# A change to a kernel

A Trainium2 kernel in Tile. Each change is traced through the code before it is run; then its result is given, and at the end why.

## The inputs

From the reference program:

~~~python
D_MODEL = 1024
BATCH = 1
SEQ = 1024
DEPTH = 2
NORM_EPS = 1e-6
N_MOD = 6
Q_BLOCK = 128
NEG_INF = -1e30
SSD_HEADS = 16
SSD_HEAD_DIM = 64
SSD_INNER = SSD_HEADS * SSD_HEAD_DIM
SSD_STATE = 128
SSD_GROUPS = 2
SSD_CONV = 4
SSD_CONV_CH = SSD_INNER + 2 * SSD_GROUPS * SSD_STATE
SSD_CHUNK = 128
MLA_HEADS = 8
MLA_Q_RANK = 384
MLA_KV_RANK = 256
MLA_NOPE = 64
MLA_ROPE = 32
MLA_V = 64
ROPE_THETA = 10000.0
GLA_HEADS = 4
GLA_DK = 128
GLA_DV = 256
GLA_GATE_RANK = 16
GLA_GATE_NORM = 16.0
GLA_CHUNK = 64
NSA_HEADS = 8
NSA_GROUPS = 2
NSA_HEAD_DIM = 64
NSA_CMP_BLOCK = 32
NSA_CMP_STRIDE = 16
NSA_CMP_HIDDEN = 256
NSA_SEL_BLOCK = 64
NSA_N_SEL = 16
NSA_WINDOW = 512
NSA_FORCE = 1e4
FFN_HIDDEN = -(-8 * D_MODEL // (3 * 256)) * 256
L0_SIZES = (SSD_INNER, SSD_CONV_CH, SSD_HEADS, MLA_Q_RANK, MLA_KV_RANK, MLA_ROPE)
L0_IN = sum(L0_SIZES)
L0_CAT = SSD_INNER + MLA_HEADS * MLA_V
L1_IN = sum(L1_SIZES)
L1_CAT = GLA_HEADS * GLA_DV + NSA_HEADS * NSA_HEAD_DIM
~~~

The reference program's inputs, by name, type and shape:

~~~text
x: float32 [1, 1024, 1024]
c: float32 [1, 1024]
positions: int32 [1, 1024]
l0_ada_w: float32 [1024, 6144]
l0_ada_b: float32 [6144]
l0_mix_pre_g: float32 [1024]
l0_mix_post_g: float32 [1024]
l0_w_in: float32 [1024, 3248]
l0_conv_w: float32 [4, 1536]
l0_conv_b: float32 [1536]
l0_dt_bias: float32 [16]
l0_a_log: float32 [16]
l0_d_skip: float32 [16]
l0_ssm_norm_g: float32 [1024]
l0_q_a_norm_g: float32 [384]
l0_w_q_b: float32 [384, 768]
l0_kv_a_norm_g: float32 [256]
l0_w_kv_b: float32 [256, 1024]
l0_w_out: float32 [1536, 1024]
l0_ffn_pre_g: float32 [1024]
l0_ffn_post_g: float32 [1024]
l0_w_gate: float32 [1024, 2816]
l0_w_up: float32 [1024, 2816]
l0_w_down: float32 [2816, 1024]
l1_ada_w: float32 [1024, 6144]
l1_ada_b: float32 [6144]
l1_mix_pre_g: float32 [1024]
l1_mix_post_g: float32 [1024]
l1_w_in: float32 [1024, 4392]
l1_w_gk2: float32 [16, 512]
l1_b_gk: float32 [512]
l1_gla_norm_g: float32 [256]
l1_cmp_pos: float32 [32, 64]
l1_cmp_k_w1: float32 [2048, 256]
l1_cmp_k_w2: float32 [256, 64]
l1_cmp_v_w1: float32 [2048, 256]
l1_cmp_v_w2: float32 [256, 64]
l1_w_out: float32 [1536, 1024]
l1_ffn_pre_g: float32 [1024]
l1_ffn_post_g: float32 [1024]
l1_w_gate: float32 [1024, 2816]
l1_w_up: float32 [1024, 2816]
l1_w_down: float32 [2816, 1024]
~~~

## The kernel

This version passes the check below. Parts that the changes do not touch are left out, as marked.

~~~python
import math
from contextlib import ExitStack
from itertools import islice
import numpy as np
import concourse.bass as bass
import concourse.tile as tile
from concourse import mybir
from concourse.masks import make_identity
F32 = mybir.dt.float32
F32R = mybir.dt.float32r
BF16 = mybir.dt.bfloat16
I32 = mybir.dt.int32
# ... lines 13 to 17 left out
P = 128
T = 1024
# ... lines 20 to 36 left out
class Trunk:
    def __init__(self, tc, I, O, dbg=None):
        self.tc, self.nc, self.I, self.O = tc, tc.nc, I, O
# ... lines 40 to 42 left out
        self.bg = []
        self.mod = {}
    def nm(self, s):
        self.n += 1
        return f"{s}_{self.n}"
    def pool(self, es, name, bufs=1, space=None, side=None):
        kw = {}
        if space is not None:
            kw["space"] = space
        if side is not None:
            kw["side"] = side
        if space is None or space is PSUM:
            kw["reuse_waits"] = "tile"
        return es.enter_context(self.tc.tile_pool(name=self.nm(name), bufs=bufs, **kw))
    def t(self, pool, shape, tag, dtype=F32, bufs=None):
        kw = {} if bufs is None else {"bufs": bufs}
        return pool.tile(list(shape), dtype, name=self.nm(tag), tag=tag, **kw)
# ... lines 60 to 73 left out
    def load_raw(self, src, width=1024):
        raw = self.t(self.rawp, [P, 1024], "raw", bufs=2)
        self.nc.sync.dma_start(raw[:, :width], src)
        return raw[:, :width]
    def split_w(self, pool, src, width=1024, tag="w", bufs=None, gains=None):
        nc = self.nc
        self.pump()
        raw = self.load_raw(src, width)
        hi = self.t(pool, [P, width], tag + "hi", F32R, bufs)
        lo = self.t(pool, [P, width], tag + "lo", F32R, bufs)
        if gains is None:
            nc.scalar.activation(hi, raw, AF.Copy)
            nc.vector.tensor_tensor(lo, raw, hi.bitcast(F32), op=ALU.subtract)
        else:
            w = width // len(gains)
            for i, g in enumerate(gains):
                c = slice(i * w, (i + 1) * w)
                nc.scalar.activation(hi[:, c], raw[:, c], AF.Copy, scale=g)
                nc.vector.scalar_tensor_tensor(lo[:, c], raw[:, c], g, hi[:, c].bitcast(F32), op0=ALU.mult,
                                               op1=ALU.subtract)
        return hi, lo
    def split(self, hi, lo, v, eng=None):
        self.nc.scalar.activation(hi, v, AF.Copy)
        (eng or self.nc.vector).tensor_tensor(lo, v, hi.bitcast(F32), op=ALU.subtract)
    def rstd(self, ss, n, inv_d, bufs=8):
# ... lines 99 to 103 left out
    def sumsq(self, x):
        ss = self.t(self.small, [P, 1], "ss", bufs=4)
        self.nc.scalar.activation(self.t(self.ring, [P, D], "junk", BF16, bufs=1), x, AF.Square, accum_out=ss)
# ... lines 107 to 115 left out
    def merge(*streams):
        live = [[0.0, total, gen] for total, gen in streams]
        while live:
            s = min(live, key=lambda v: v[0] / v[1])
            c = next(s[2], None)
# ... lines 121 to 128 left out
    def pump(self):
        while self.bg:
            if next(self.bg[0], self) is not self:
                return
            self.bg.pop(0)
    def drain(self):
        while self.bg:
# ... lines 136 to 140 left out
    def setup(self, es):
        nc, I = self.nc, self.I
        self.const = self.pool(es, "const")
        self.small = self.pool(es, "small")
        self.rawp = self.pool(es, "raw")
        self.dram = self.pool(es, "scratch", space=DRAM)
# ... lines 147 to 172 left out
    def setup_gains(self):
        nc, I, c = self.nc, self.I, self.const
        self.adab = []
        self.gains = {}
        for l in range(2):
            b = self.t(c, [P, 6 * KD], f"adab{l}")
            nc.sync.dma_start(b, I[f"l{l}_ada_bc"])
            self.adab.append(b)
            for s in ("mix", "ffn"):
                g = self.t(c, [P, KD], f"g{l}{s}")
                nc.sync.dma_start(g, I[f"l{l}_{s}_pre_g"])
                self.gains[l, s] = g
    def load_ada(self, src):
        raw = self.t(self.ring, [P, 1024], "ada", bufs=1)
        self.nc.sync.dma_start(raw, src)
        return raw
    def ada_acc(self, l, j, acc):
# ... lines 190 to 192 left out
        raw = load(0)
        for k in range(KD):
            yield 0.0
            if k == 0:
                nc.vector.tensor_scalar(acc, raw, self.cs[:, 0:1], None, op0=ALU.mult)
            else:
                nc.vector.scalar_tensor_tensor(acc, raw, self.cs[:, k:k + 1], acc, op0=ALU.mult, op1=ALU.add)
            if k + 1 < KD:
                raw = load(k + 1)
# ... lines 202 to 229 left out
    def ada_later(self, l, j, key):
        acc = self.t(self.ring, [P, 1024], "adaacc", bufs=1)
        yield from self.ada_acc(l, j, acc)
        sub = "mix" if j < 3 else "ffn"
        if j % 3 == 2:
            self.mod[key] = yield from self.ada_gate(l, j, acc, f"l{l}_{sub}_post_g")
# ... lines 236 to 240 left out
    def slab(self, n, dtype=F32R):
        return self.t(self.slabs, [P, 4, 512], f"slab{n % 8}", dtype)
    def hT_blocks(self, n):
        q = [(self.slab(n + 2 * k), self.slab(n + 2 * k + 1)) for k in range(2)]
# ... lines 245 to 248 left out
    def first_h(self, pool, hT):
        nc, I = self.nc, self.I
# ... lines 251 to 276 left out
        self.w0 = self.split_w(self.ring, I["l0_w_in"][0])
# ... lines 278 to 332 left out
    def store_x(self, xt, i, last=False):
        if last:
            self.nc.sync.dma_start(self.O["o"][i * P:(i + 1) * P, :], xt)
        else:
            d = self.t(self.dram, [P, D], f"x{i}", bufs=2)
            self.nc.sync.dma_start(d, xt)
            self.x[i] = d
    def dense_t(self, w, hT, half, ps, cols=slice(0, 512)):
        hi, lo = w
        for k in range(KD):
            self.mm3(ps, hi[:, k * P:(k + 1) * P], lo[:, k * P:(k + 1) * P],
# ... lines 344 to 346 left out
    def chunk(self, name, n, hT, each, after=None, bank=None, late=False, w=None, order=(0, 1)):
        if w is None:
            w = self.split_w(self.ring, self.I[name][n])
# ... lines 350 to 369 left out
    def side_by_side(self, *gens):
        live = list(gens)
        while live:
            live = [g for g in live if self.half(g)]
    def rope_tables(self, pool, tmp):
        nc, I = self.nc, self.I
# ... lines 376 to 386 left out
        nc.vector.tensor_scalar(k, k, magic, None, op0=ALU.subtract)
# ... lines 388 to 405 left out
    def softplus_parts(self, pool, x, shape, tag, bufs=2):
# ... lines 407 to 412 left out
        nc.vector.scalar_tensor_tensor(e, u, -1.0, e, op0=ALU.add, op1=ALU.subtract)
        nc.scalar.activation(u, u, AF.Ln)
        nc.vector.tensor_tensor(u, u, e, op=ALU.subtract)
# ... lines 416 to 421 left out
    def to_cat(self, dram, j, a):
        self.nc.sync.dma_start(dram[:, :, j, :].rearrange("t p c -> p t c"), a.rearrange("p (t c) -> p t c", c=P))
    def dt_chain(self, keep, tmp, dtT):
        nc, I, S = self.nc, self.I, self.S
# ... lines 426 to 449 left out
        S["csT"] = self.t(self.dram, [16, T], "csT")
        nc.sync.dma_start(S["csT"], csT)
    def mixer0_ssd(self, hT, keep):
        nc, I, S = self.nc, self.I, self.S
        S["xbc"] = self.t(self.dram, [NT, P, XBC_N, P], "xbc")
        S["z"] = self.t(self.dram, [NT, P, Z_N, P], "zs")
        S["y"] = self.t(self.dram, [NT, P, 8, P], "yraw")
        S["kpe"] = self.t(self.dram, [64, T], "kpe")
        kvh, kvl = S["kv"] = self.t(keep, [P, 2, T], "kvhi", F32R), self.t(keep, [P, 2, T], "kvlo", F32R)
        with ExitStack() as e:
# ... lines 460 to 498 left out
            def latent():
                sq = []
                for j in range(2):
                    sq.append(self.t(tmp, [P, T], "ca", bufs=3))
                    def each(h, hs, ps):
                        nc.scalar.activation(sq[j][:, hs], ps, AF.Square)
                        nc.scalar.activation(kvh[:, j, hs], ps, AF.Copy, scale=gkv[:, j:j + 1])
                        nc.vector.scalar_tensor_tensor(kvl[:, j, hs], ps, gkv[:, j:j + 1], kvh[:, j, hs].bitcast(F32),
                                                       op0=ALU.mult, op1=ALU.subtract)
# ... lines 508 to 514 left out
    def ssd_tile(self, pool, c):
# ... lines 516 to 539 left out
        for g in range(2):
            hs = slice(g * 8, g * 8 + 8)
            csb = self.t(pool, [P, 8, P], "csb", bufs=2)
            csbs.append(csb)
            nc.sync.dma_start(csb, S["csT"][g * 8:g * 8 + 8, c * P:(c + 1) * P].partition_broadcast(P))
            m = self.t(pool, [P, 8, P], "lm", bufs=2)
            ms.append(m)
            for h in range(8):
                nc.vector.tensor_scalar(m[:, h, :], csb[:, h, :], cs[:, g * 8 + h:g * 8 + h + 1], 0.0,
                                        op0=ALU.subtract, op1=ALU.min)
            nc.scalar.activation(m, m, AF.Exp)
            nc.vector.tensor_tensor(m, m, bcast(cbm[:, g, :], 1, 8), op=ALU.mult)
            nc.vector.tensor_tensor(dec[:, hs], csb[:, :, P - 1], cs[:, hs], op=ALU.subtract)
# ... lines 553 to 606 left out
    def mixer0_latent(self, hT, keep):
        nc, I, S = self.nc, self.I, self.S
# ... lines 609 to 611 left out
        with ExitStack() as e:
# ... lines 613 to 615 left out
            def dense():
                sq = []
                for j in range(3):
                    sq.append(self.t(tmp, [P, T], "sq", bufs=3))
                    def each(h, hs, ps):
                        nc.scalar.activation(sq[j][:, hs], ps, AF.Square)
                        nc.scalar.activation(qh[:, j, hs], ps, AF.Copy, scale=gq[:, j:j + 1])
                        nc.vector.scalar_tensor_tensor(ql[:, j, hs], ps, gq[:, j:j + 1], qh[:, j, hs].bitcast(F32),
                                                       op0=ALU.mult, op1=ALU.subtract)
# ... lines 625 to 639 left out
        nc, I, S = self.nc, self.I, self.S
# ... lines 641 to 666 left out
    def mla_pair(self, pool, p):
        nc, I, S = self.nc, self.I, self.S
# ... lines 669 to 681 left out
        for j in range(2):
# ... lines 683 to 694 left out
            qs.append((th, tl))
        o = self.t(pool, [P, T], "oT", bufs=1)
        for i in range(NT):
# ... lines 698 to 700 left out
            for j in range(2):
# ... lines 702 to 711 left out
                pts.append(self.p_transpose(pool, pm, i + 1))
# ... lines 713 to 749 left out
    def out_early(self, pool, wpool, l, gain, gated=False):
# ... lines 751 to 755 left out
        def pair(n, i, q):
            ct = self.t(pool, [P, 4, P], "cat", bufs=2)
            if gated and n == 0:
                z = self.t(pool, [P, 4, P], "catz", bufs=1)
                nc.sync.dma_start(ct, S["y"][i][:, 4 * q:4 * q + 4, :])
                nc.sync.dma_start(z, S["z"][i][:, 4 * q:4 * q + 4, :])
                nc.gpsimd.tensor_tensor(ct, ct, z, op=ALU.mult)
                nc.sync.dma_start(S["cat"][i][:, 4 * q:4 * q + 4, :], ct)
                nc.scalar.activation(z, ct, AF.Square)
                nc.gpsimd.tensor_tensor(z[:, 0:2, :], z[:, 0:2, :], z[:, 2:4, :], op=ALU.add)
                zs = self.t(pool, [P, P], "zsum", bufs=2)
                nc.gpsimd.tensor_tensor(zs, z[:, 0, :], z[:, 1, :], op=ALU.add)
            else:
                zs = None
                nc.sync.dma_start(ct, S["cat"][i][:, 4 * q:4 * q + 4, :])
            hi = self.t(pool, [P, 4, P], "cathi", F32R, bufs=2)
            lo = self.t(pool, [P, 4, P], "catlo", F32R, bufs=2)
            self.split(hi, lo, ct)
            return hi, lo, zs
        steps = [(n, i, q) for n in range(2) for i in range(NT) for q in range(2)]
        nxt = pair(*steps[0])
        for k, (n, i, q) in enumerate(steps):
            if i == q == 0:
                w = [self.split_w(wpool, self.I[f"l{l}_w_outA"][n, j], tag=f"wa{j}",
                                  gains=[g[:, 2 * j:2 * j + 1], g[:, 2 * j + 1:2 * j + 2]]) for j in range(4)]
            (hi, lo, zs), nxt = nxt, pair(*steps[k + 1]) if k + 1 < len(steps) else None
            if q == 0 or gated:
                ps = self.cx()
            for kk in range(4):
                wh, wl = w[2 * q + kk // 2]
                cs = HALVES[kk % 2]
                self.mm3(ps, hi[:, kk, :], lo[:, kk, :], wh[:, cs], wl[:, cs], kk == 0 and (q == 0 or gated),
                         kk == 3 and (q == 1 or gated))
                if kk == 1:
                    yield 1.3
            if zs is not None:
                pr = self.sm()
                nc.tensor.matmul(pr[:, 0:1], zs, self.ones[:, 0:1], start=True, stop=True)
                ss = self.t(self.small, [P, 1], "ss1", bufs=2)
                nc.vector.tensor_copy(ss, pr[:, 0:1])
                nc.gpsimd.tensor_copy(rs[:, i, q:q + 1], self.rstd(ss, 1, 1.0 / 512))
            if q == 0:
                y = self.t(pool, [P, 512], "yst", bufs=2)
                if gated:
                    nc.scalar.activation(y, ps, AF.Copy, scale=rs[:, i, 0:1])
            else:
                if gated:
                    nc.vector.scalar_tensor_tensor(y, ps, rs[:, i, 1:2], y, op0=ALU.mult, op1=ALU.add)
                else:
                    nc.scalar.copy(y, ps)
                nc.sync.dma_start(S["ypart"][i][:, HALVES[n]], y)
            yield 1.3
        self.wb = [self.split_w(wpool, self.I[f"l{l}_w_outB"][k], tag=f"wa{k}") for k in range(4)]
    def mix_cat(self, i):
        ct = self.t(self.mixp[0], [P, 4, P], "mcat", bufs=2)
        self.nc.sync.dma_start(ct, self.S["cat"][i][:, 8:12, :])
        return ct
    def mix_in(self, i):
        nc, S = self.nc, self.S
        near, far = self.mixp
        ct = self.mixc.pop(0)
        y = self.t(near, [P, D], "my0", bufs=1) if i % 3 == 0 else self.t(far, [P, D], "my1", bufs=2)
        nc.sync.dma_start(y, S["ypart"][i])
        pool = far if i % 2 else near
        hi = self.t(pool, [P, 4, P], "mhi", F32R, bufs=1)
        lo = self.t(pool, [P, 4, P], "mlo", F32R, bufs=1)
        self.split(hi, lo, ct, nc.gpsimd)
        return hi, lo, y
    def first_mix(self, pool):
        self.mixp = [pool, None]
        self.mixc = [self.mix_cat(0), self.mix_cat(1)]
        self.mix0 = self.mix_in(0)
    def mix_tiles(self, pool, gate, a, s, F, B):
        nc, S = self.nc, self.S
        xn = {}
        self.mixp[1] = pool
        for i in range(NT + 2):
            if i < NT:
                hi, lo, y = self.mix_in(i) if i else self.mix0
                if i + 2 < NT:
                    self.mixc.append(self.mix_cat(i + 2))
                xn[i] = y
                ps = self.big()
                self.natural(ps, [(hi[:, k, :], lo[:, k, :]) for k in range(4)], self.wb)
                nc.vector.tensor_tensor(y, y, ps, op=ALU.add)
                xt = self.postnorm(pool, y, i, gate)
                self.store_x(xt, i)
                self.normalise(xt, y)
            if i >= 2:
                self.to_blocks(xn.pop(i - 2), i - 2, a, s, F, B)
            yield
    def natural(self, ps, lhs, rhs):
        n = len(lhs)
        for k, ((hi, lo), (wh, wl)) in enumerate(zip(lhs, rhs)):
            for l, r in ((hi, wh), (hi, wl), (lo, wh)):
                for ms in HALVES:
# ... lines 852 to 886 stand in the diff
        blk = lambda: self.t(blkp, [P, 512], "blk", bufs=10)
        B = [(self.slab(2 * q), self.slab(2 * q + 1)) for q in range(2)]
        f12, f21, f11, f22 = (self.slab(k, F32) for k in range(4, 8))
        F = [[f11, f12], [f21, f22]]
        mixpool = self.pool(ew, "wout", side=far)
        mix = self.mix_tiles(mixpool, m[f"gate_m{l}"], m[f"af{l}"], m[f"sf{l}"], F, B)
        names = ("gate", "up")
        def product(ps, w, c, b, start):
            for k in range(4):
                cs = slice(c * 512 + k * P, c * 512 + (k + 1) * P)
                self.mm3(ps, w[0][:, cs], w[1][:, cs], b[0][:, k, :], b[1][:, k, :], start and k == 0, k == 3, True)
        turns, user = [0], {}
        extra = {}
        def place(n):
            return n % 3 if n < 6 else (n - 6) % 4
        def wtile():
            n = turns[0]
            turns[0] += 1
            if place(n) < 3:
                return self.t(self.ring, [P, 1024], "whi", F32R), self.t(self.ring, [P, 1024], "wlo", F32R)
            s = self.slab(7).rearrange("p k c -> p (k c)")
            return s[:, :1024], s[:, 1024:]
        def wpair(w, cols, src, eng=None):
            hi, lo = w[0][:, cols], w[1][:, cols]
            nc.scalar.activation(hi, src, AF.Copy)
            (eng or nc.vector).tensor_tensor(lo, src, hi.bitcast(F32), op=ALU.subtract)
        FIRST, SECOND, BOTH = slice(0, 512), slice(512, 1024), slice(0, 1024)
# ... lines 914 to 920 stand in the diff
            nc.sync.dma_start(r, src)
            raws[mt, pm, which] = r
        def prep(mt, pm, j):
            w = wtile()
            a, b = raws.get((mt, pm, "a")), raws.get((mt, pm, "b"))
            if j == "h":
                wpair(w, BOTH, raws[mt, pm, "h"])
            elif j == 0:
                wpair(w, BOTH, a)
            elif j == 1:
                s = a[:, FIRST]
                tt(s, s, b[:, FIRST], op=ALU.subtract)
                wpair(w, SECOND, s)
                tt(s, b[:, SECOND], s, op=ALU.subtract)
                wpair(w, FIRST, s)
                tt(a[:, SECOND], a[:, SECOND], s, op=ALU.subtract)
                tt(b[:, FIRST], b[:, FIRST], b[:, SECOND], op=ALU.add)
            elif j == 2:
                wpair(w, BOTH, b)
            else:
                wpair(w, FIRST, a[:, SECOND])
            return w
        ublk, cblk = {}, {}
        def first(mt, pm, w):
            ps = self.cx()
            product(ps, w, 0, B[0], True)
            u = blk()
            nc.scalar.copy(u, ps)
            return ps, u
        def second(mt, pm, w, ps):
            product(ps, w, 1, B[1], False)
            if mt == 0:
                c = cblk[pm] = blk()
                nc.scalar.activation(c, ps, AF.Silu)
            else:
                tt(cblk[pm], cblk[pm], ps, op=ALU.mult)
                nc.sync.dma_start(hid[0, pm], cblk.pop(pm) if pm < self.HEADS else cblk[pm])
        for _ in range(6):
            next(mix)
        for pm in range(2):
            ws, ps = [], []
            for mt in range(2):
                w = self.t(self.ring, [P, 1024], "whi", F32R), self.t(self.ring, [P, 1024], "wlo", F32R)
                wpair(w, BOTH, self.load_raw(I[f"l{l}_w_{names[mt]}"][2 * pm]))
                ws.append(w)
            for mt in range(2):
                p, u = first(mt, pm, ws[mt])
                nc.sync.dma_start(uq[mt, pm], u)
                ps.append(p)
            next(mix)
            for mt in range(2):
                second(mt, pm, ws[mt], ps[mt])
# ... lines 973 to 978 stand in the diff
        T = {}
        gen = self.make_T((f11, f12, f21, f22), more, T)
        order = [(mt, p) for ps in (("1", "2"), ("6", "7"), ("4", "5"), ("3",)) for p in ps for mt in range(2)]
        WT = {"1": 0, "2": 0, "6": 1, "7": 1, "4": 2, "5": 2, "3": 3}
        seq = [(pm, mt, p) for pm in range(2, self.HEADS) for mt, p in order[:4]]
        seq += [(pm, mt, p) for pm in range(self.NM) for mt, p in order if pm >= self.HEADS or p not in "12"]
        def wkey(pm, mt, p):
            return pm, mt, "h" if pm < self.HEADS and p in "12" else WT[p]
        need, last = {}, {}
        for t, s in enumerate(seq):
            need.setdefault(wkey(*s), t)
            last[wkey(*s)] = t
        todo = sorted(need, key=lambda k: need[k])
        W = {}
# ... lines 993 to 1002 stand in the diff
                if place(n) in user and last[user[place(n)]] >= t:
                    break
                pm, mt, j = key = todo[0]
                if j == "h":
                    if (mt, pm, "h") not in raws:
                        break
                elif (mt, pm, "a") not in raws or (j and (mt, pm, "b") not in raws):
                    break
                todo.pop(0)
                user[place(n)] = key
# ... lines 1013 to 1023 stand in the diff
            ptt(s1, h12, h22, op=ALU.add)
            store(5, s1)
            ptt(s2, s1, h11, op=ALU.subtract)
            store(2, s2)
            ptt(s3, h11, h12, op=ALU.subtract)
            store(3, s3)
            ptt(h12, h21, s2, op=ALU.subtract)
            store(6, h12)
        def reload(pm):
            for mt in range(2):
                u = ublk[mt, pm] = blk()
                nc.sync.dma_start(u, uq[mt, pm])
# ... lines 1036 to 1049 stand in the diff
            if p == "1":
                st["x"], u = first(mt, pm, w)
                if pm < self.HEADS:
                    nc.sync.dma_start(uq[mt, pm], u)
                else:
                    ublk[mt, pm] = u
            elif p == "2":
                second(mt, pm, w, st["x"])
                if mt and pm == self.HEADS - 1:
                    reload(0)
            elif p == "6":
                ps = self.sm()
                product(ps, w, 0, T["2"], True)
                u = ublk[mt, pm]
                tt(u, u, ps, op=ALU.add)
            elif p == "7":
                if mt == 0:
                    big["z"] = self.big()
                ps = big["z"][:, HALVES[mt]]
                product(ps, w, 1, T["3"], True)
                st["u3"] = blk()
                tt(st["u3"], ublk[mt, pm], ps, op=ALU.add)
            elif p == "4":
                ps = big["z"][:, HALVES[mt]]
                product(ps, w, 1, T["4"], False)
                c = st["c21"] = blk()
                tt(c, ublk[mt, pm], ps, op=ALU.add)
                if mt == 0:
                    nc.scalar.activation(c, c, AF.Silu)
                else:
                    ptt(c, c, state[pm, 0]["c21"], op=ALU.mult)
                    nc.sync.dma_start(hid[1, pm], c)
            elif p == "5":
                if mt == 0 and pm < self.HEADS:
                    cblk[pm] = blk()
                    nc.sync.dma_start(cblk[pm], hid[0, pm])
                if mt and pm + 1 < self.HEADS:
                    reload(pm + 1)
                if mt == 0:
                    big["v"] = self.big()
                ps = big["v"][:, HALVES[mt]]
                product(ps, w, 0, T["1"], True)
                c = st["u3"]
                tt(c, c, ps, op=ALU.add)
                if mt == 0:
                    nc.scalar.activation(c, c, AF.Silu)
                else:
                    ptt(c, c, state[pm, 0]["u3"], op=ALU.mult)
                    nc.sync.dma_start(hid[4, pm], c)
            else:
                ps = big["v"][:, HALVES[mt]]
                product(ps, w, 0, T["b"], False)
                u = ublk[mt, pm]
                tt(u, u, ps, op=ALU.add)
                if mt == 0:
                    nc.scalar.activation(u, u, AF.Silu)
                    state[pm, 0]["u"] = u
                else:
                    g = state.pop((pm, 0))
                    finish(pm, g, u, st["u3"], st["c21"])
                    state.pop((pm, 1))
        self.drain()
        ef.close()
        en.close()
# ... lines 1114 to 1141 stand in the diff
        slots, used = {}, [0]
        def source(p, pm):
            if p in "123":
                k = p != "1"
                return I[f"l{l}_w_down"][(2 * pm + k) * P:(2 * pm + k + 1) * P, :][:, SECOND if p == "3" else FIRST]
# ... lines 1147 to 1153 stand in the diff
            return self.t(pools["near"], [P, 1024], "ab", bufs=4)
        def prep(n):
            p, pm = jobs[n]
            r = raw(n)
            nc.sync.dma_start(r[:, FIRST], hid[HID[p], pm])
            nc.sync.dma_start(r[:, SECOND], source(p, pm))
            k = n % NS
            if 6 <= k < 9:
                s = self.t(pools["far"], [P, 4, 512], f"x{k}", F32R)
            else:
                s = self.slab(k if k < 6 else k - 3)
            hi, lo = (s[:, k:k + 2, :].rearrange("p k c -> p (k c)") for k in (0, 2))
            nc.scalar.activation(hi, r, AF.Copy)
            tt(lo, r, hi.bitcast(F32), op=ALU.subtract)
            slots[n] = s
        def advance():
            while len(slots) < min(used[0] + NS, len(jobs)):
                prep(len(slots))
        for n in range(EARLY):
            prep(n)
            yield
        pool = pools["far"]
        y = self.t(pool, [P, NT, D], "y")
        acc = self.t(pool, [P, 4, 512], "uacc")
        def run(p, banks, start, then, after=None, each=None, whole=NM):
            n = ORDER.index(p) * NM
            def part(t, pm):
                s, ts = slots[n + pm], slice(t * P, (t + 1) * P)
                self.mm3(banks[t], s[:, 0, ts], s[:, 2, ts], s[:, 1, :], s[:, 3, :], start and pm == 0, pm == NM - 1,
                         True)
                if pm == NM - 1:
                    then(t, banks[t])
            for pm in range(whole):
                advance()
                for t in range(4):
                    part(t, pm)
                used[0] += 1
                if each:
                    each(pm)
            advance()
            for t in range(4):
                for pm in range(whole, NM):
                    part(t, pm)
                if after:
                    after(t)
            used[0] = n + NM
        def four():
            return [self.sm(), self.sm(), self.cx(), self.cx()]
        def pairs():
            b = [self.big() for _ in range(2)]
            return [b[k // 2][:, HALVES[k % 2]] for k in range(4)]
        def copy(dst):
            def then(t, ps):
                (nc.scalar.copy if t % 2 else nc.vector.tensor_copy)(dst(t), ps)
            return then
        def add(dst, src):
            def then(t, ps):
                tt(dst(t), src(t), ps, op=ALU.add)
            return then
        U = lambda t: acc[:, t, :]
        C11 = lambda t: y[:, t, FIRST]
        C12 = lambda t: y[:, t, SECOND]
        C21 = lambda t: y[:, t + 4, FIRST]
        C22 = lambda t: y[:, t + 4, SECOND]
        hT = {}
        def front(i):
            yi = y[:, i, :]
# ... lines 1221 to 1257 left out
    def spill(self, n, hT, dst, scale=1.0, silu=False, **kw):
        nc = self.nc
        u = []
        def each(h, hs, ps):
            if h == 0:
                u.append(self.t(self.ltmp, [P, T], "ca", bufs=3))
# ... lines 1264 to 1269 left out
    def mixer1_start(self, hT):
        nc, S = self.nc, self.S
        S["gq"] = self.t(self.dram, [4, P, T], "gq")
        S["gk"] = self.t(self.dram, [4, P, T], "gk")
        gt = []
        def misc(h, hs, ps):
            if h == 0:
                gt.append(self.t(self.ltmp, [P, T], "ca", bufs=3))
# ... lines 1278 to 1289 left out
    def mixer1_gla(self, hT, mid, side, starts):
        nc, I, S = self.nc, self.I, self.S
        S["gv"] = self.t(self.dram, [4, P, NT, 256], "gv")
        S["gg"] = self.t(self.dram, [4, P, 2, T], "gg")
        S["nq"] = self.t(self.dram, [4, P, T], "nq")
        S["glr"] = self.t(mid, [16, T], "glr")
        S["gate"] = self.t(mid, [P, NT, 24], "gate")
        with ExitStack() as e:
            tmp = self.ltmp = self.pool(e, "mix1", side=side)
            gp = self.pool(e, "gla", side=side)
# ... lines 1300 to 1313 left out
            for _ in gla_dense(0):
# ... lines 1315 to 1319 left out
    def dense_n(self, src, hT, out):
        w = [self.split_w(self.ring, s) for s in src]
# ... lines 1322 to 1336 left out
    def mixer1_nsa(self, hT, keep, side):
        nc, I, S = self.nc, self.I, self.S
# ... lines 1339 to 1344 left out
        with ExitStack() as e:
            tmp = self.pool(e, "nsakv", side=side)
            cp = self.t(tmp, [P, 2, 16], "cmppos")
            nc.sync.dma_start(cp, I["cmp_pos"])
            def to_compress(b):
                z = self.t(tmp, [P, T + 16], "zc", bufs=2)
                nc.gpsimd.memset(z[:, T:], 0.0)
                for _ in self.chunk("l1_w_in", 21 + b, hT, lambda h, hs, ps: nc.scalar.copy(z[:, hs], ps)):
                    pass
                return z
            def keys(b):
                def each(h, hs, ps):
                    for g in range(2):
                        src = slice(g * 64, g * 64 + 64)
                        oth = slice(64 - g * 64, P - g * 64)
                        hi, lo = S["khi"][b][g], S["klo"][b][g]
                        for dst in (src, oth):
                            nc.scalar.activation(hi[dst, hs], ps[src, :], AF.Copy)
                        for dst in (src, oth):
                            nc.vector.tensor_tensor(lo[dst, hs], ps[src, :], hi[src, hs].bitcast(F32), op=ALU.subtract)
# ... lines 1365 to 1369 left out
    def compress(self, tmp, z, cp, b):
        nc, I, S = self.nc, self.I, self.S
        kv = "kv"[b]
        hh = self.cx()
        for r in range(2):
            zb = self.t(tmp, [P, 8, 2, 64], "zb")
            src = z[:, r * 16:r * 16 + T].rearrange("p (n k e) -> p e k n", k=8, e=2)
            for g in range(2):
                gs = slice(g * 64, g * 64 + 64)
                for q in range(2):
                    nc.vector.tensor_tensor(zb[q * 64:q * 64 + 64, :, g, :], src[gs, q],
# ... lines 1381 to 1420 left out
        nc, I, S = self.nc, self.I, self.S
# ... lines 1422 to 1429 left out
    def gla_head(self, pool, h):
        nc, I, S = self.nc, self.I, self.S
# ... lines 1432 to 1444 left out
        nc.vector.scalar_tensor_tensor(x, x, 0.0, l, op0=ALU.min, op1=ALU.subtract)
# ... lines 1446 to 1452 left out
        def decayed(lev):
# ... lines 1454 to 1458 left out
            if w > 1:
                nc.gpsimd.tensor_tensor(yv[:, :, 0, :], ref, bv[:, :, 0, :], op=ALU.subtract)
                nc.gpsimd.tensor_tensor(yv[:, :, 1, :], bv[:, :, 1, :], ref, op=ALU.subtract)
                nc.scalar.activation(y, y, AF.Exp, scale=SC)
                nc.vector.tensor_tensor(yv[:, :, 0, :], yv[:, :, 0, :], vw(k)[:, :, 0, :], op=ALU.mult)
            else:
                nc.gpsimd.tensor_copy(yv[:, :, 0, :], vw(q)[:, :, 0, :])
                nc.gpsimd.tensor_tensor(yv[:, :, 1, :], bv[:, :, 1, :], ref, op=ALU.subtract)
# ... lines 1467 to 1482 left out
        for lev in range(7):
# ... lines 1484 to 1504 left out
            if lev == 6:
                nc.gpsimd.tensor_tensor(kd.rearrange("p (c l) -> p c l", l=P), bcast(bch[:, :, P - 1], 2, P), bch, op=ALU.subtract)
# ... lines 1507 to 1538 left out
        for m in range(2):
            sq.append(self.t(pool, [P, T], "gy", bufs=3))
# ... lines 1541 to 1555 left out
    def nsa_heads(self, pool):
        cur = {}
        yield from self.nsa_prep(pool, 0, cur)
        for hg in range(4):
# ... lines 1560 to 1562 left out
            for c in self.nsa_tiles(pool, hg, cur):
                yield c
                n += 1
                if n % 4 == 0:
                    yield next(prep, 0.0)
            yield from prep
            cur = nxt
    def nsa_prep(self, pool, hg, out):
        nc, I, S = self.nc, self.I, self.S
# ... lines 1572 to 1578 left out
        for g in range(2):
            src = slice(g * 64, g * 64 + 64)
            oth = slice(64 - g * 64, P - g * 64)
            q = self.t(pool, [P, T], f"nq{g}", F32R, bufs=2)
            nc.scalar.activation(q[src, :], qf[src, :], AF.Copy)
            nc.vector.tensor_tensor(q[oth, :], qf[src, :], q[src, :].bitcast(F32), op=ALU.subtract)
            qs.append(q)
# ... lines 1586 to 1588 left out
        for h in range(2):
# ... lines 1590 to 1602 left out
            nc.vector.tensor_tensor(e, e, bcast(mx, 3, 64), op=ALU.subtract)
# ... lines 1604 to 1620 left out
    def nsa_tiles(self, pool, hg, ops):
# ... lines 1622 to 1624 left out
        for i in range(NT):
            tk = slice(i * P, (i + 1) * P)
            po = self.sm()
            for b in range(2):
                pts = []
                k0 = 0 if b == 0 else max(0, i - 4)
                nb = i + 1 - k0
                n = nb * P
                for g in range(2):
                    ps = self.big()
                    kh, kl = S["khi"][b][g], S["klo"][b][g]
                    for c in range(0, n, 512):
                        w = min(512, n - c)
                        w2 = max(w, 256)
                        if k0 * P + c + w2 > T:
                            w2 = w
                        kc = slice(k0 * P + c, k0 * P + c + w2)
                        oc = slice(c, c + w2)
                        nc.tensor.matmul(ps[:, oc], qs[g][:, tk], kh[:, kc], start=True, stop=False)
                        nc.tensor.matmul(ps[:, oc], qs[g][:, tk], kl[:, kc], start=False, stop=True)
                    end = 1024 if b == 0 else 1664
                    e = self.softmax_bias(pool, ps[:, :n], bias[:, end - n:end], 16.0 ** -g,
                                          gate[:, i, g * 4 + hg, 1 + b:2 + b])
                    pts.append(self.p_transpose(pool, e, nb))
                    yield 0.35 * nb
                for kb in range(nb):
                    for g in range(2):
                        gs = slice(g * 64, g * 64 + 64)
                        nc.tensor.matmul(po[gs, :P], S["V"][:, k0 + kb, b * P + g * 64:b * P + g * 64 + 64],
                                         pts[g][:, kb, :], start=(b == 0 and kb == 0), stop=False)
            nc.tensor.matmul(po[:, :P], S["vcbd"], pcT[:, tk], start=False, stop=True)
            nc.vector.tensor_copy(o[:, tk], po[:, :P])
            if hg == 3:
                nc.sync.dma_start(S["cat"][i][:, 8 + hg, :], o[:, tk])
        if hg < 3:
            self.to_cat(S["cat"], 8 + hg, o)
    def softmax_bias(self, pool, ps, bias, scale, gate):
        nc = self.nc
        n = ps.shape[-1]
        nm = self.t(self.small, [P, 1], "nm", bufs=4)
        e = self.t(pool, [P, 1024], "pexp", bufs=self.np)[:, :n]
        nc.vector.tensor_tensor_reduce(e, ps, bias, -scale, 3e38, op0=ALU.add, op1=ALU.min, accum_out=nm)
        rs = self.t(self.small, [P, 1], "rs", bufs=4)
        nc.scalar.activation(e, e, AF.Exp, bias=nm, scale=-1.0, accum_out=rs)
        nc.vector.tensor_scalar(rs, rs, 1e-30, None, op0=ALU.max)
        nc.vector.reciprocal(rs, rs)
        nc.vector.tensor_scalar(rs, rs, gate, None, op0=ALU.mult)
        nc.gpsimd.tensor_scalar(e, e, rs, 0.0, op0=ALU.mult, op1=ALU.add)
        return e
    def scratch(self):
        self.S = {"cat": self.t(self.dram, [NT, P, CAT_N, P], "cat"), "ypart": self.t(self.dram, [NT, P, D], "ypart")}
    def h_pools(self, es, side):
        self.ring = self.pool(es, "ring", bufs=3, side=side)
        self.slabs = self.pool(es, "slabs", side=side)
    def layer0(self, ew):
        self.scratch()
        with ExitStack() as e0:
            self.h_pools(e0, "right")
            hT = [self.hT_blocks(4 * h) for h in range(2)]
            with ExitStack() as e:
                self.first_h(self.pool(e, "pre"), hT)
            self.bg = [self.ada_later(0, 2, "gate_m0"), self.ada_later(0, 3, "sf0"), self.ada_later(0, 4, "af0")]
            ek = ExitStack()
            self.mixer0_ssd(hT, self.pool(ek, "keep0"))
            self.mixer0_latent(hT, self.pool(ek, "keepq"))
            self.drain()
        wpool = self.pool(ew, "outW", side="right")
        with ek:
# ... lines 1693 to 1699 stand in the diff
        self.bg = [self.ada_later(1, 2, "gate_m1"), self.ada_later(1, 3, "sf1"), self.ada_later(1, 4, "af1")]
        with ExitStack() as em:
            mid = self.pool(em, "mid1", side="right")
            self.mixer1_gla(hT, mid, "right", starts)
            keep = self.pool(em, "keep1", side="right")
            self.mixer1_nsa(hT, keep, "right")
            self.drain()
            close_hT()
            wpool = self.pool(ew, "outW", side="left")
# ... lines 1709 to 1715 stand in the diff
        with ExitStack() as es:
            self.setup(es)
            m = self.mod
            near, far = "left", "right"
            for l in range(2):
                ew = ExitStack()
                if l == 0:
                    self.layer0(ew)
                else:
                    self.layer1(ew, hT, e0.close, self.starts)
                e0 = ExitStack()
                self.h_pools(e0, near)
                self.bg = [self.ada_later(l, 5, f"gf{l}")]
                if l == 0:
                    self.bg += [self.ada_later(1, 0, "s1"), self.ada_later(1, 1, "a1")]
                hT = self.ffn(l, near, far, ew)
                near, far = far, near
            e0.close()
    def next_starts(self, hT):
        self.scratch()
        self.starts = self.mixer1_start(hT)
        return self.starts
def _colform(v):
    v = np.asarray(v)
    return v.reshape(-1, P).T
def _chunks(w):
    K, N = w.shape
    return w.reshape(K // P, P, N // P, P).transpose(2, 1, 0, 3).reshape(N // P, P, K)
def lay_out(inp):
    a = {k: np.asarray(v) for k, v in inp.items()}
    L = {}
    L["x"] = a["x"].reshape(T, D)
    L["c"] = _colform(a["c"].reshape(D))
    L["positions"] = a["positions"].reshape(T)
    inv = (10000.0 ** (-np.arange(0, 32, 2) / 32)).astype(np.float32)
    r = np.arange(P)
    L["rope_inv"] = np.stack([inv[r % 16], np.where(r % 32 < 16, -1.0, 1.0)], 1).astype(np.float32)
    L["rep32"] = (np.arange(64)[:, None] % 32 == r[None, :] % 32).astype(np.float32)
    for l in range(2):
        L[f"l{l}_ada_w"] = a[f"l{l}_ada_w"]
        L[f"l{l}_ada_b"] = a[f"l{l}_ada_b"].reshape(1, 6 * D)
        L[f"l{l}_ada_bc"] = _colform(a[f"l{l}_ada_b"])
        for s in ("mix", "ffn"):
            L[f"l{l}_{s}_pre_g"] = _colform(a[f"l{l}_{s}_pre_g"])
            L[f"l{l}_{s}_post_g"] = a[f"l{l}_{s}_post_g"].reshape(1, D)
        L[f"l{l}_w_gate"] = _chunks(a[f"l{l}_w_gate"])
        L[f"l{l}_w_up"] = _chunks(a[f"l{l}_w_up"])
        L[f"l{l}_w_down"] = a[f"l{l}_w_down"]
    w = a["l0_w_in"]
    z, xbc, dt, qa, kva, kpe = np.split(w, np.cumsum([1024, 1536, 16, 384, 256]), axis=1)
    sw = np.concatenate([kpe[:, 16:], kpe[:, :16]], 1)
    misc = np.concatenate([kpe, sw, dt, dt, dt, dt], 1)
    L["l0_w_in"] = _chunks(np.concatenate([misc, qa, kva, xbc, z], 1))
    L["l0_conv_w"] = a["l0_conv_w"].reshape(4, XBC_N, P).transpose(2, 1, 0)
    L["l0_conv_b"] = _colform(a["l0_conv_b"])
    L["dt_par"] = np.stack([a["l0_dt_bias"], a["l0_a_log"]])
    L["l0_d_skip"] = _colform(np.repeat(a["l0_d_skip"], 64))
    L["l0_ssm_norm_g"] = _colform(a["l0_ssm_norm_g"])
    L["l0_q_a_norm_g"] = _colform(a["l0_q_a_norm_g"])
    L["l0_kv_a_norm_g"] = _colform(a["l0_kv_a_norm_g"])
    wq = a["l0_w_q_b"].reshape(384, MLA_H, 96)
    nope, pe = wq[:, :, :64], wq[:, :, 64:]
    sw = np.concatenate([pe[:, :, 16:], pe[:, :, :16]], 2)
    ev = np.concatenate([nope, pe, sw], 2)
    od = np.concatenate([pe, sw, nope], 2)
    wq = np.where((np.arange(MLA_H) % 2 == 0)[None, :, None], ev, od).reshape(384, MLA_H * P)
# ... lines 1782 to 1797 left out
    L["l1_gla_g"] = _colform(np.tile(a["l1_gla_norm_g"], 4))
# ... lines 1799 to 1819 left out
    arrays, I = {}, {}
# ... lines 1821 to 1823 left out
        I[name] = nc.dram_tensor(key, a.shape, mybir.dt.from_np(a.dtype), kind="ExternalInput").ap()
# ... lines 1825 to 1829 left out
~~~

## The check

Each version is built for the chip and then run in the instruction-level simulator with its race detector on. The run must end, and the outputs must be finite and agree with the reference within bounds. A version can fail by a data race, a semaphore race, a deadlock, NaN or inf, wrong values, a read of memory that it has not written, or a refusal by the build. The simulator fills memory that was never written with NaN and refuses most reads of bytes that still belong to an earlier tile. Tile gives a tile its slot at its first write; tiles of one tag take their slots in the order in which the code first writes them, while other ready work may be reordered; a deadlock over slots is found when the kernel is built.

## Change 1, to the kernel above

~~~diff
--- before.py
+++ after.py
@@ -852,35 +852,37 @@
                     self.nc.tensor.matmul(ps[:, ms], l, r[:, ms], start=(k == 0 and l is hi and r is wh),
                                           stop=(k == n - 1 and l is lo))
     NM = NHC // 2
-    HEADS = 4
+    HEADS = 5
     def make_T(self, F, pool, T):
         nc = self.nc
         tt = nc.vector.tensor_tensor
         f11, f12, f21, f22 = F
         room = lambda k, dtype=F32R: self.t(pool, [P, 4, 512], f"T{k}", dtype)
-        def pair(src, hi, lo, eng):
+        def pair(src, hi, lo):
             nc.scalar.activation(hi, src, AF.Copy)
-            eng.tensor_tensor(lo, src, hi.bitcast(F32), op=ALU.subtract)
+            tt(lo, src, hi.bitcast(F32), op=ALU.subtract)
             return hi, lo
         tt(f11, f12, f11, op=ALU.subtract)
         t2 = room(6, F32)
         tt(t2, f22, f11, op=ALU.subtract)
-        tt(f21, f21, t2, op=ALU.subtract)
-        T["2"] = pair(t2, room(0), room(1), nc.vector)
+        T["2"] = pair(t2, room(0), room(1))
         yield
         tt(f12, f22, f12, op=ALU.subtract)
-        T["3"] = pair(f12, room(2), room(6), nc.vector)
-        T["4"] = pair(f21, room(3), self.slab(4), nc.gpsimd)
+        tt(f21, f21, t2, op=ALU.subtract)
+        T["3"] = pair(f12, room(2), room(6))
         yield
-        T["1"] = pair(f11, room(4), self.slab(5), nc.vector)
-        T["b"] = pair(f22, room(5), self.slab(6), nc.gpsimd)
+        T["4"] = pair(f21, room(3), self.slab(4))
+        yield
+        T["1"] = pair(f11, room(4), self.slab(5))
+        yield
+        T["b"] = pair(f22, room(5), self.slab(6))
         yield
     def ffn(self, l, near, far, ew):
         nc, I, m = self.nc, self.I, self.mod
         S = self.S
         tt, ptt = nc.vector.tensor_tensor, nc.gpsimd.tensor_tensor
         hid = self.t(self.dram, [7, self.NM, P, 512], "hid")
-        wt = self.t(self.dram, [2, self.NM, P, 1024], "wt")
+        wt = self.wt
         uq = self.t(self.dram, [2, self.HEADS, P, 512], "uq")
         en = ExitStack()
         blkp = self.pool(en, "blk", side=near)
@@ -914,7 +916,7 @@
         raws = {}
         def load(mt, pm, which):
             src = I[f"l{l}_w_{names[mt]}"][2 * pm + (which == "b")]
-            if which == "b":
+            if which == "b" or pm == 2 and which == "h":
                 r = self.t(self.rawp, [P, 1024], "raw", bufs=2)
             else:
                 r = self.t(extra["pool"], [P, 1024], "rawa", bufs=4)
@@ -973,6 +975,8 @@
             next(mix)
         next(mix, None)
         ew.close()
+        em = ExitStack()
+        em.enter_context(self.tc.manual_schedule())
         ef = ExitStack()
         more = self.pool(ef, "more", side=far)
         extra["pool"] = self.pool(ef, "fw", side=far)
@@ -993,10 +997,12 @@
         loads = [(mt, pm, "h") for pm in range(2, self.HEADS) for mt in range(2)]
         loads += [(mt, pm, which) for pm in range(self.NM) for which in "ab" for mt in range(2)]
         free = {"a": 4, "b": 2}
+        def home(mt, pm, which):
+            return "b" if which == "b" or pm == 2 and which == "h" else "a"
         state = {}
         def advance(t):
-            while loads and free[loads[0][2].replace("h", "a")]:
-                free[loads[0][2].replace("h", "a")] -= 1
+            while loads and free[home(*loads[0])]:
+                free[home(*loads[0])] -= 1
                 load(*loads.pop(0))
             while todo and need[todo[0]] - t <= 6:
                 n = turns[0]
@@ -1013,11 +1019,14 @@
                 W[key] = prep(mt, pm, j)
                 if j == 2:
                     free["b"] += 1
-                if j in (3, "h"):
+                if j == 3:
                     free["a"] += 1
+                if j == "h":
+                    free[home(mt, pm, j)] += 1
         def finish(pm, g, u, u3, c21):
             def store(n, v):
                 nc.sync.dma_start(hid[n, pm], v)
+            ptt = tt if pm == self.NM - 1 else nc.gpsimd.tensor_tensor
             h11, h21, h22, h12 = cblk.pop(pm), c21, u3, u
             ptt(h12, h12, g["u"], op=ALU.mult)
             s1, s2, s3 = g["u"], g["c21"], g["u3"]
@@ -1036,14 +1045,13 @@
         big = {}
         pools = {}
         out = self.ffn_out(l, hid, wt, extra["pool"], pools)
-        self.bg.append(self.down_sums(l, wt))
         for t, (pm, mt, p) in enumerate(seq):
             advance(t)
-            if pm >= 1 and t > 20 and t % 2 == 0:
+            if t > 24 and t % 3 == 0:
                 self.pump()
-            if len(seq) - 7 <= t < len(seq) - 3:
+            if len(seq) - t in (7, 6, 5, 4, 2, 1):
                 next(out)
-            if t in (0, 2, 4):
+            if t in (0, 6, 8, 10, 12):
                 next(gen)
             st = state.setdefault((pm, mt), {})
             w = W.get(wkey(pm, mt, p))
@@ -1114,28 +1122,32 @@
         with ExitStack() as eo:
             pools["near"] = self.pool(eo, "ab", side=near)
             pools["far"] = self.pool(eo, "fout", side=far)
-            return next(out)
-    def down_sums(self, l, wt):
+            hT = next(out)
+        em.close()
+        return hT
+    def down_sums(self, l):
         nc = self.nc
         tt = nc.gpsimd.tensor_tensor
         FIRST, SECOND = HALVES
+        self.wt = self.t(self.dram, [2, self.NM, P, 1024], f"wt{l}")
         for pm in range(self.NM):
-            c, d = (self.t(self.ring, [P, 1024], tag, bufs=1) for tag in ("ada", "adaacc"))
+            c, d = (self.t(self.rawp, [P, 1024], "raw", bufs=2) for _ in range(2))
             for k, r in enumerate((c, d)):
                 nc.sync.dma_start(r, self.I[f"l{l}_w_down"][(2 * pm + k) * P:(2 * pm + k + 1) * P, :])
-            yield 0.0
+            yield 1.0
             tt(c[:, FIRST], c[:, SECOND], c[:, FIRST], op=ALU.subtract)
             tt(c[:, SECOND], d[:, SECOND], c[:, SECOND], op=ALU.subtract)
+            yield 1.0
             tt(d[:, SECOND], d[:, SECOND], c[:, FIRST], op=ALU.subtract)
             tt(d[:, FIRST], d[:, FIRST], d[:, SECOND], op=ALU.subtract)
             for k, r in enumerate((c, d)):
-                nc.sync.dma_start(wt[k, pm], r)
-            yield 0.0
+                nc.sync.dma_start(self.wt[k, pm], r)
+            yield 1.0
     def ffn_out(self, l, hid, wt, fw, pools):
         nc, I, m = self.nc, self.I, self.mod
         tt = nc.vector.tensor_tensor
         FIRST, SECOND = HALVES
-        NM, EARLY, NS = self.NM, 4, 11
+        NM, EARLY, NS = self.NM, 6, 11
         ORDER = "1267453"
         HID = {"1": 0, "2": 1, "6": 2, "7": 3, "4": 4, "5": 5, "3": 6}
         jobs = [(p, pm) for p in ORDER for pm in range(NM)]
@@ -1147,7 +1159,7 @@
             k, c = {"5": (0, FIRST), "7": (0, SECOND), "4": (1, FIRST), "6": (1, SECOND)}[p]
             return wt[k, pm][:, c]
         def raw(n):
-            if n < 2:
+            if n < 2 or n in (4, 5):
                 return self.t(fw, [P, 1024], "rawa", bufs=4)
             if n < 4 or n % 3 == 0:
                 return self.t(self.rawp, [P, 1024], "raw", bufs=2)
@@ -1693,7 +1705,8 @@
             with ExitStack() as e:
                 self.np, self.nt = 2, 2
                 self.merge((175.0, self.mla(self.pool(e, "mla"))),
-                           (80.0, self.out_early(self.pool(e, "outA"), wpool, 0, "l0_ssm_norm_g", True)))
+                           (80.0, self.out_early(self.pool(e, "outA"), wpool, 0, "l0_ssm_norm_g", True)),
+                           (33.0, self.down_sums(0)))
                 self.first_mix(wpool)
         self.dump("cat", self.S["cat"])
     def layer1(self, ew, hT, close_hT, starts):
@@ -1709,7 +1722,8 @@
             with ExitStack() as e:
                 self.np, self.nt = 4, 4
                 self.merge((200.0, self.nsa_heads(self.pool(e, "nsa", side="right"))),
-                           (80.0, self.out_early(self.pool(e, "outA", side="right"), wpool, 1, "l1_gla_g")))
+                           (80.0, self.out_early(self.pool(e, "outA", side="right"), wpool, 1, "l1_gla_g")),
+                           (33.0, self.down_sums(1)))
                 self.first_mix(wpool)
         self.dump("cat1", self.S["cat"])
     def run(self):
~~~

### Trace

1. The hunks, in order.
- `HEADS` 4→5. `make_T` moves `f21 -= t2` after the first `yield`, puts every subtract on the Vector engine and yields five times. `wt` becomes `self.wt`; `uq` grows with `HEADS`.
- `load`: the two `pm == 2` "h" raws move to tag `raw` (2 slots).
- `manual_schedule()` is entered after `ew.close()` and left by `em.close()` at the end of `ffn`.
- `home`/`free`: slot accounting for the moved raws.
- `finish`: Vector engine instead of GpSimd for the last `pm`.
- Main loop: `pump` at `t > 24`, every third t; six `next(out)`; `next(gen)` at t in (0, 6, 8, 10, 12).
- `down_sums` moves into the two merges, on tag `raw`, with a `wt{l}` scratch.
- `ffn_out`: `EARLY` 6, and `raw(4)`, `raw(5)` use `rawa`.

2. Sizes. `FFN_HIDDEN` = 11·256 = 2816, so NHC = 22 and `NM` = 11. `seq` has 3 heads (pm 2, 3, 4) of 4 steps, t = 0..11. Then pm 0..4 take 10 steps each and pm 5..10 take 14 each: 12 + 50 + 84 = 146. pm 0 uses "6" at t = 12, 13; "7" at 14, 15; "4" at 16, 17; "5" at 18, 19; "3" at 20, 21.

3. `make_T` values. Does moving `tt(f21, f21, t2)` let `room(6)` be overwritten first? The subtract precedes `pair(f12, room(2), room(6))` in the code, so t2's last read comes before the second T6 tile's first write. The values are unchanged. T["2"], "3", "4", "1", "b" are made at t = 0, 6, 8, 10, 12 and first read at 12, 14, 16, 18, 20. There are five yields and five calls, so no StopIteration.

4. Slabs inside `make_T`. f12, f21, f11, f22 are slabs 4, 5, 6, 7, one slot each (`slabs` has the default `bufs=1`). `slab(4)` is written in T["4"] after f12's last read in T["3"]; `slab(5)` in T["1"] after f21's last read in T["4"]; `slab(6)` in T["b"] after f11's last read in T["1"]. All three follow in code order. f22 in slab 7 is last read by `pair(f22, room(5), self.slab(6))`, at the fifth `next(gen)`, t = 12.

5. Who else takes slab 7? `wtile` returns `self.slab(7)` when `place(n)` is 3; the first such n is 9, as (9−6)%4 = 3. The keys in order of need are: n = 0, 1 for (2,mt,h); 2, 3 for (3,mt,h); 4, 5 for (4,mt,h); 6, 7 for (0,mt,1), needs 12 and 13; 8, 9 for (0,mt,2), needs 16 and 17. With four heads n = 9 was (0,1,3), need 17, and all of `make_T` had run by t = 4.

6. When is n = 9 prepared? Tracing `advance`:
- t = 0: the loads are two pm 2 "h" (b: 2→0) and four "h" of pm 3, 4 (a: 4→0). n = 0, 1, 2 are prepared in places 0, 1, 2, giving b = 2 and a = 1. n = 3 (place 0) breaks because last of (2,0,h) is 2.
- t = 1: (0,0,a) is loaded. t = 3: n = 3 runs, a = 1.
- t = 4: (1,0,a), (0,0,b) and (1,0,b) are loaded; n = 4 runs, since last of (2,1,h) is 3. n = 5 waits for last of (3,0,h), 6, and runs at t = 7.
- t = 8: n = 6 runs (last of (3,1,h) is 7). n = 7 needs place 1, whose user (4,0,h) has last 10, so it runs at t = 11.
- t = 11: n = 8 needs place 2, whose user (4,1,h) has last 11; 11 >= 11, break.
- t = 12: n = 8 runs. The loop goes on: need 17 − 12 = 5 <= 6, place 3 is not in `user`, and `raws[1,0,"a"]` and `raws[1,0,"b"]` were loaded at t = 4. So n = 9 is prepared in `advance(12)`.

7. Is that before or after f22's last read? The body runs `advance(t)` first and `next(gen)` later. So at t = 12 the code writes the new slab 7 tile, `nc.scalar.activation(hi, src, AF.Copy)` in `wpair(w, BOTH, b)`, and only then issues `nc.scalar.activation(hi, src, AF.Copy)` reading f22, plus the Vector subtract reading f22. The new tile needs slab 7's only slot. The slot is released after all accessors of f22, and two of them come later in code.

8. Can the later reads go first? Under the usual scheduling, other ready work may be reordered, and the f22 reads depend on neither n = 9 nor its slot, so they could be pulled ahead. But this region is now inside `self.tc.manual_schedule()`, whose name says that the order of the code is the order of issue. The six `next(out)` calls agree with that reading: n = 4 takes slab 4 at t = 144, after "4" (t = 140, 141), and n = 5 takes slab 5 at t = 145, after "5" (t = 142, 143). In code order the ScalarE activation of n = 9 waits for f22's release, and the ScalarE activation that reads f22 stands behind it. The Trainium skill's PSUM page says that the ScalarE queue is strict FIFO, so the second cannot pass the first. That is a cycle.

9. Does `user` guard the place? `user[3]` is set only by `wtile` clients; f22 is never entered, so nothing delays n = 9 by a step. The cycle is met in both layers, first in layer 0.

10. `raw` in the merges. `down_sums` holds both `raw` slots across yields while `split_w` in `out_early` also loads a `raw` tile. This stands outside `manual_schedule`. Once loaded, the chain of c and d (GpSimd subtracts, stores to `wt`) needs nothing from `split_w`, so the blocked load can be passed by ready work. The arithmetic is unchanged. `down_sums(l)` is exhausted by `merge` before `ffn(l)` reads `self.wt`, so every byte is written under that name.

11. Tail buffers. `raw(0)`, `raw(1)` at t = 139, 140 take `rawa` slots left by pm 9. `raw(2)`, `raw(3)` follow the j = 2 preparations of pm 10, whose needs are t = 140 and 141. `raw(4)`, `raw(5)` at t = 144, 145 follow the j = 3 preparations, needed at 144 and 145, in the same iterations' `advance` or earlier. No conflict appears.

12. `home`. pm 2 "h" takes from and returns to "b"; pm 3, 4 "h" to "a". Loads and frees balance. `finish` on the Vector engine takes SBUF operands only, which is legal.

13. Weighing. Values, scratch ownership and the tail order hold. The fault is slab 7 at t = 12: its new tile is written in code before T["b"] has read f22, on one in-order engine and with one slot. Its only escape is reordering by the scheduler, which `manual_schedule` appears to give up; what that context does is not printed. The forecast is a deadlock over the slab 7 slot, found when the kernel is built.

Verdict before the run: it deadlocks (chance of passing: 13 in 100).

### Result

The version deadlocked.

~~~text
DeadlockException: Deadlock detected!
Tile slab7_1567_7822 (needed by I-7823, InstActivation from kernel.py::913) is waiting for a slot of tag 'slab7' of pool 'slabs_1359' (bufs=1); all of that tag's slots are held by slab7_1370_6813.
Tile raw_1572_7845 (needed by I-7846, InstDMACopy from kernel.py::923) is waiting for a slot of tag 'raw' of pool 'raw_3' (bufs=2); all of that tag's slots are held by raw_1536_7646, raw_1571_7843.
If the tiles on a line above must be live at the same time, raise bufs= for their tag or give some of them another tag.
  line 1840, in kernel: with tile.TileContext(nc) as tc:
~~~

## Trying a fix

Step 7 found it: `slab7_1567_7822` is n = 9's weight tile, waiting at t = 12 for f22, `slab7_1370_6813`. Line two follows: `raw_1536_7646`, likely n = 9's unread source, keeps `raw_1572_7845` waiting. The fifth `next(gen)` must precede `advance(12)`.

~~~diff
--- before.py
+++ after.py
@@ -1052,5 +1052,5 @@
             if len(seq) - t in (7, 6, 5, 4, 2, 1):
                 next(out)
-            if t in (0, 6, 8, 10, 12):
+            if t in (0, 6, 8, 10, 11):
                 next(gen)
             st = state.setdefault((pm, mt), {})
~~~

At t = 11 both reads of f22 are in the code before `advance(12)` writes the new slab 7 tile. `slab(6)` still follows f11's last read at t = 10, and T["b"] is first used at t = 20. Five calls remain, and no tile is added. With n = 9 free, the two `raw` slots turn over. The remaining risk is a second slot cycle in the left-out tail of `ffn_out`, inside the same manual schedule. Chance of passing: 83 in 100.

The patched version passed the check.

The run confirms that moving the fifth `next(gen)` to t = 11 clears the slab 7 deadlock; the `raw` line left with it. It does not test the patched version on a chip. The patch cures the fault for the check: both reads of f22 now precede the new write. It gives up one turn of the change's spread of `make_T`. Calling `next(gen)` before `advance(t)` would also order that turn, untested.

## Why change 1 failed

The rule comes from the message and the run: a tag with `bufs=1` has one slot, and the first write of its next tile waits for the last use of the old tile. Under `manual_schedule` this deadlocks when a reader of the old tile cannot pass that write, as here, where the ScalarE read of f22 for `T["b"]` stands behind the ScalarE write of n = 9. Before the change the order of the loop protected these lines: `gen` had finished by t = 4, well ahead of the first tile that `wtile` sends to slab 7.

On a chip. The build stops while the instructions are being ordered, so no program exists and nothing reaches a chip.

The trace in hindsight. The forecast was right, and steps 6 and 7 decided it; the preparations that they count recount as given from the code.

Step 8 guessed from its name that `manual_schedule` keeps code order; the message and the pass of the patched version fit that. Step 2 took NHC = 22 without a printed definition, and step 10 took on trust the exhaustion of `down_sums` by `merge`, partly left out, and the passing of a blocked load. The patched version keeps that code and passes, so the step 10 doubt is settled for the check. The trace did not foresee the `raw` line, a consequence, and the run showed no second fault.

To carry over. When a change adds tiles ahead of a rotating placement, or spreads the last readers of a one-slot tag over more loop turns, recount which tile first takes that slot and compare its step, within the same turn too, with the last read of the old tile under a fixed code order.
